# A change to a kernel

A Trainium2 kernel in Tile. Each change is traced through the code before it is run; then its result is given, and at the end why.

## The inputs

From the reference program:

~~~python
D_MODEL = 1024
BATCH = 1
SEQ = 512
DEPTH = 1
HEAD_DIM = 64
MOBA_HEADS = 8
NSA_HEADS = 8
NSA_GROUPS = 2
NSA_HPG = NSA_HEADS // NSA_GROUPS
N_HEADS_TOTAL = MOBA_HEADS + NSA_HEADS
MOBA_WIDTH = MOBA_HEADS * HEAD_DIM
NSA_WIDTH = NSA_HEADS * HEAD_DIM
NSA_KV_WIDTH = NSA_GROUPS * HEAD_DIM
MOBA_BLOCK = 256
MOBA_TOPK = 3
CMP_LEN = 32
CMP_STRIDE = 16
CMP_HIDDEN = 256
SEL_BLOCK = 64
SEL_TOPN = 16
WINDOW = 512
NUM_BUCKETS = 32
MAX_DISTANCE = 1024
Q_CHUNK = 64
EPS = 1e-6
NEG = -1e30
BIG = 1e30
SPLIT_SIZES = (MOBA_WIDTH, MOBA_WIDTH, MOBA_WIDTH, MOBA_WIDTH, NSA_WIDTH, NSA_KV_WIDTH, NSA_KV_WIDTH, NSA_KV_WIDTH, NSA_KV_WIDTH, NSA_KV_WIDTH, NSA_KV_WIDTH, 3 * NSA_HEADS, NSA_WIDTH, 2 * D_MODEL)
IN_WIDTH = sum(SPLIT_SIZES)
kernel_name = 'hybrid_moba_nsa_gated_block'
_drawn_inputs = setup_inputs
def setup_inputs(seed: int = 0) -> dict:
    key = jax.random.key(seed)
    ks = jax.random.split(key, 19)
    def normal(k, shape, s):
        return jax.random.normal(k, shape, jnp.float32) * s
    def gain(k, shape):
        return 1.0 + 0.1 * jax.random.normal(k, shape, jnp.float32)
    L = DEPTH
    flat = CMP_LEN * HEAD_DIM
    return {
        'x': normal(ks[0], (BATCH, SEQ, D_MODEL), 1.0),
        'norm_w': gain(ks[1], (L, D_MODEL)),
        'w_in': normal(ks[2], (L, D_MODEL, IN_WIDTH), D_MODEL ** -0.5),
        'q_norm_a': gain(ks[3], (L, HEAD_DIM)),
        'k_norm_a': gain(ks[4], (L, HEAD_DIM)),
        'q_norm_b': gain(ks[5], (L, HEAD_DIM)),
        'k_norm_cmp': gain(ks[6], (L, HEAD_DIM)),
        'k_norm_sel': gain(ks[7], (L, HEAD_DIM)),
        'k_norm_win': gain(ks[8], (L, HEAD_DIM)),
        'cmp_pos_k': normal(ks[9], (L, CMP_LEN, HEAD_DIM), 0.1),
        'cmp_w1_k': normal(ks[10], (L, flat, CMP_HIDDEN), flat ** -0.5),
        'cmp_w2_k': normal(ks[11], (L, CMP_HIDDEN, HEAD_DIM), CMP_HIDDEN ** -0.5),
        'cmp_pos_v': normal(ks[12], (L, CMP_LEN, HEAD_DIM), 0.1),
        'cmp_w1_v': normal(ks[13], (L, flat, CMP_HIDDEN), flat ** -0.5),
        'cmp_w2_v': normal(ks[14], (L, CMP_HIDDEN, HEAD_DIM), CMP_HIDDEN ** -0.5),
        'rel_bias': normal(ks[15], (NUM_BUCKETS, N_HEADS_TOTAL), 0.5),
        'w_branch_a': normal(ks[16], (L, MOBA_WIDTH, D_MODEL), MOBA_WIDTH ** -0.5),
        'w_branch_b': normal(ks[17], (L, NSA_WIDTH, D_MODEL), NSA_WIDTH ** -0.5),
        'w_out': normal(ks[18], (L, D_MODEL, D_MODEL), D_MODEL ** -0.5),
    }
def setup_inputs(seed=0):
    import zlib
    import numpy as np
    out = dict(_drawn_inputs(seed))
    spreads = {}
    factors = {'norm_w': 3.103,
     'q_norm_a': 8.0,
     'k_norm_a': 8.0,
     'q_norm_b': 8.0,
     'k_norm_cmp': 8.0,
     'k_norm_sel': 8.0,
     'k_norm_win': 8.0,
     'cmp_pos_k': 8.0,
     'cmp_pos_v': 7.002}
    for name, (base, spread) in spreads.items():
        noise = np.random.default_rng([zlib.crc32(name.encode()), seed]).standard_normal(out[name].shape)
        drawn = base * np.exp(spread * noise) if base else spread * noise
        out[name] = jnp.asarray(drawn.astype(out[name].dtype))
    for name, factor in factors.items():
        out[name] = (out[name] * factor).astype(out[name].dtype)
    return out
~~~

## The kernel

This version passes the check below. Parts that the changes do not touch are left out, as marked.

~~~python
import heapq
import itertools
from collections import deque
from contextlib import ExitStack
import numpy as np
import concourse.bass as bass
import concourse.tile as tile
from concourse import mybir
from concourse._compat import with_exitstack
F32 = mybir.dt.float32
F32R = mybir.dt.float32r
AF = mybir.ActivationFunctionType
ALU = mybir.AluOpType
AX = mybir.AxisListType
S = 512
D = 1024
DH = 64
P = 128
NT = S // P
KT = D // P
NEG = -1e30
EPS = 1e-6
TW = 640
NG = 16
C32 = 32
CMPH = 256
COFF, NCST = {}, 0
for _n, _w in (("ident", P), ("ii", DH), ("cmask", NT * C32), ("rowv", NT), ("hmask", 2), ("pos", 32), ("w2", 256)):
# ... lines 29 to 37 stand in the diff
DX = 6.5e3
DSUM = 6.5e3
NRAW = 6
SCRATCH = 2048
NWARM = 44
LAT = 60
SHARE_A = 1.0
SHARE_F = 1.1
# ... lines 46 to 50 left out
QA, KA_, VA, ZA, QB, KC, VC, KSL, VSL, KWN, VWN, GB, ZB, GM = (
# ... lines 52 to 65 left out
def tok_layout():
    lay, n = {}, 0
    for name, cols in tok_pieces().items():
        kk = WT // len(cols)
# ... lines 70 to 73 left out
def hybrid_kernel(ctx: ExitStack, tc: tile.TileContext, x, x0, xT, wtok, wchan, wgate, gains, w1,
                  relone, wbr, wout, consts, out):
    nc = tc.nc
    cp = ctx.enter_context(tc.tile_pool(name="cp", bufs=1))
    wp = ctx.enter_context(tc.tile_pool(name="wp", bufs=NW))
    pg = ctx.enter_context(tc.tile_pool(name="pg", bufs=2, space=bass.MemoryType.PSUM))
    pss = ctx.enter_context(tc.tile_pool(name="pss", bufs=2, space=bass.MemoryType.PSUM))
    pst = ctx.enter_context(tc.tile_pool(name="pst", bufs=3, space=bass.MemoryType.PSUM))
    pso = ctx.enter_context(tc.tile_pool(name="pso", bufs=1, space=bass.MemoryType.PSUM))
    drp = ctx.enter_context(tc.tile_pool(name="drp", bufs=1, space=bass.MemoryType.DRAM))
# ... lines 84 to 86 left out
    def nm(s):
        uid[0] += 1
        return f"{s}{uid[0]}"
    now = [0.0]
    heap, seq = [], itertools.count()
    free = {"A": 1900.0, "D": 0.0, "P": 800.0, "Q": 400.0}
    OUT = {"A": 105, "D": 85, "P": 30}
    done, marked = {}, {}
    ap_ = ctx.enter_context(tc.tile_pool(name="att", bufs=NATT))
    sp = ctx.enter_context(tc.tile_pool(name="sp", bufs=2))
    RES = {"g": (pg, 2), "s": (pss, 2), "t": (pst, 3), "o": (pso, 1), "sb": (sp, 3), "gmt": (sp, 3), "nraw": (sp, 2),
           "ph": (sp, 3), "P": (sp, 2), "p0": (sp, 2), "T": (sp, 2), "pf": (sp, 2)}
    held = {k: [] for k in RES}
# ... lines 100 to 107 left out
    def cd(n):
        return 65 + 1.045 * n
# ... lines 110 to 113 left out
    def either(n):
        return {"d": cd(n), "P": cg(n)}
    def ends(k, t, n):
        t = max(t, free[k.upper()])
# ... lines 118 to 121 left out
    class Chain:
        def __init__(c, t=None, held=False):
            c.t = now[0] if t is None else t
            c.q = deque()
            c.held = held
        def start(c, t):
            c.t, c.held = t, False
            if c.q:
                c.push()
        def push(c):
            heapq.heappush(heap, (c.t, next(seq), c))
        def do(c, cost, fn, frees=None, slot=None):
            c.q.append((cost, fn, frees, slot))
            if len(c.q) == 1 and not c.held:
                c.push()
            return c
        def mark(c, *names):
            def f():
                for n in names:
                    done[n] = c.t
                    for fn in marked.pop(n, ()):
# ... lines 143 to 145 left out
        def after_mark(name, fn):
            if name in done:
                fn()
            else:
                marked.setdefault(name, []).append(fn)
        def call(c, fn):
            return c.do(None, fn)
        def step(c):
            cost, fn, frees, slot = c.q[0]
            if slot:
                t = room(slot)()
                if t is None:
                    waiters[slot].append(c)
# ... lines 159 to 163 left out
            if cost is None:
                fn()
            else:
                end, k = min((ends(k, c.t, n), k) for k, n in cost.items())
                if k in lock:
                    lock[k] = end
                free[k.upper()] = end
                c.t = end + OUT[k.upper()] + LAT
                fn(ENG[k])
            if frees is not None:
# ... lines 174 to 177 left out
        def ready(c):
            return None if c.q or c.held else c.t
    def dma(dst, src, n, t=None):
        nc.sync.dma_start(out=dst, in_=src)
        free["Q"] = max(free["Q"], (now[0] if t is None else t) + 1000) + max(450, n * P / 360)
        return free["Q"] + 1000
    def run_until(t):
        now[0] = max(now[0], t)
        while heap and heap[0][0] <= now[0]:
            heapq.heappop(heap)[2].step()
    def alloc(tag, name, shape=(P, 512), dt=F32):
        pool, n = RES[tag]
        t = pool.tile(list(shape), dt, name=nm(name), tag=tag, bufs=n)
        keep.append(t)
        h = held[tag]
        if len(h) >= n:
            h.remove(min((z for z in h if z[0] is not None), key=lambda z: z[0]))
        owner[id(t)] = o = [None, tag]
        h.append(o)
        return t
    def psum(tag, name, dt=F32):
        return alloc(tag, name, dt=dt)
    def release(t, when=None):
        o = owner[id(t)]
        o[0] = now[0] if when is None else when
# ... lines 203 to 206 left out
    def room(*tags):
        def f():
            r = 0.0
            for tag in tags:
                if len(held[tag]) >= RES[tag][1]:
                    t = [z[0] for z in held[tag] if z[0] is not None]
# ... lines 213 to 227 left out
    class Stream:
        def __init__(w, raws, bufs, hi, lo):
            w.raws, w.bufs, w.mk_hi, w.mk_lo = raws, bufs, hi, lo
            w.raw, w.out, w.chain, w.i, w.loaded, w.freed = {}, {}, {}, 0, 0, 0
        def load(w, force=False):
            i = w.loaded
            if i < len(w.raws) and i - w.freed < (NRAW if force else w.bufs):
                src, n = w.raws[i]
                t = wp.tile([P, WT], F32, name=nm("wr"), tag="wraw", bufs=NRAW)[:, :n]
                w.raw[i] = t, dma(t, src, 4 * n)
                w.loaded += 1
        def used(w):
            w.freed += 1
            while w.loaded < len(w.raws) and w.loaded - w.freed < w.bufs:
                w.load()
        def split(w, upto):
            while len(w.chain) < min(upto, len(w.raws)):
# ... lines 245 to 253 left out
                def f(e, hi=hi, raw=raw):
                    if e is nc.scalar:
                        e.copy(hi, raw)
                    else:
                        e.tensor_scalar(hi, raw, 1.0, 1.0, op0=ALU.mult, op1=ALU.mult)
                c.do({"A": ca(n), "P": 78 + n}, f).mark((w, 0, i))
                c.do(either(n), lambda e, hi=hi, lo=lo, raw=raw: e.tensor_sub(lo, raw, hi.bitcast(F32))).mark((w, 1, i))
                c.call(w.used)
        def take(w, n, width):
            w.split(w.i + n)
            r = []
            for i in range(w.i, w.i + n):
                hi, lo = w.out.pop(i)
# ... lines 267 to 270 left out
    def mm3(dst, sts, mvs, rows=1, start=True, stop=True, again=False):
        n = len(sts)
        cost = cm(dst.shape[-1]) * rows
        for k in range(0, n, rows):
            ks = range(k, k + rows)
            cs = {id(z[2]): z[2] for i in ks for z in (sts[i], mvs[i]) if z[2]}.values()
# ... lines 277 to 284 left out
    hh = cp.tile([P, KT, S], F32R, name="hh")
    hl = cp.tile([P, KT, S], F32R, name="hl")
# ... lines 287 to 300 left out
    R = cp.tile([P, S], F32, name="R")
# ... lines 302 to 314 left out
    def rsqrt_mean(c, dst, ss, n, w, parts=P):
        v = (lambda z: z() if callable(z) else z)
        c.do({"D": 70}, lambda e: e.tensor_scalar(v(ss), v(ss), 1.0 / n, EPS, op0=ALU.mult, op1=ALU.add))
        c.do({"p": 430 + 150 * w}, lambda e: e.tensor_tensor(v(dst), v(ss), mhalf[:parts, :w], op=ALU.pow))
    def att(name, dt=F32R):
        return ap_.tile([P, 512], dt, name=nm(name), tag="a")
    first = alloc("P", "x0", (P, 1280))
    w8 = first[:, S:S + KT]
    xts = [first[:, :S]] + [att("x", F32) for _ in range(1, KT)]
# ... lines 324 to 326 left out
    now[0] = 700.0
    xat[0] = dma(first[:, :S + KT], x0, 2080)
    pw = pg.tile([P, 512], F32, name="pw", tag="g")
    for _ in range(NWARM):
        nc.tensor.matmul(pw[:, :P], warm[:, :1].to_broadcast([P, P]), warm[:, :1].to_broadcast([P, P]), start=True,
                         stop=True)
    def x_split(k):
# ... lines 334 to 336 left out
        c.do({"d": 666}, lambda e: e.scalar_tensor_tensor(hl[:, k, :], xts[k], w, hh[:, k, :].bitcast(F32),
                                                          op0=ALU.mult, op1=ALU.subtract),
             first if k == KT - 1 else None).mark(f"xl{k}")
    sq_sum = att("sq", F32)
    sums = Chain(0.0)
    def x_square(k):
        c, b = Chain(xat[k] + XQ), {}
        def f(e):
            b["t"] = alloc("gmt", "xsq") if k else sq_sum
            e.activation(b["t"], xts[k], AF.Square)
        def add():
# ... lines 348 to 352 left out
        c.do({"A": ca(512)}, f, None, "gmt" if k else None).call(add)
    rx_todo = []
    def with_rx(fn):
        if "rx" in done:
            fn()
        else:
            rx_todo.append(fn)
    def x_rms():
        yield need("sq")
        yield room("o")
        ps = psum("o", "pss")
# ... lines 364 to 367 left out
        c.do({"D": 70}, lambda e: e.tensor_scalar(rx, ps[:, :NT], 1.0 / D, EPS, op0=ALU.mult, op1=ALU.add), ps)
        c.do({"p": 1030}, lambda e: e.tensor_tensor(rx, rx, mhalf[:, :NT], op=ALU.pow))
        c.mark("rx").call(lambda: [fn() for fn in rx_todo])
# ... lines 371 to 373 left out
    def x_diag(c):
        c.call(lambda: setattr(c, "t", max(c.t, done["ident"])))
        c.do({"p": 160}, lambda e: e.tensor_scalar(nrx, rx, -1.0, 1.0, op0=ALU.mult, op1=ALU.mult))
        rh, rl = (cp.tile([P, NT], dt_, name=n_) for n_, dt_ in (("rxh", F32R), ("rxl", F32)))
        c.do({"p": 160}, lambda e: e.tensor_scalar(rh, rx, 1.0, 1.0, op0=ALU.mult, op1=ALU.mult))
        c.do({"D": 70}, lambda e: e.tensor_sub(rl, rx, rh.bitcast(F32)))
        for r in (rh.bitcast(F32), rl):
            d = att("dg")
            dg.append(d)
# ... lines 383 to 387 left out
    def x_rows():
        yield need("dg")
        yield room("t")
        ps = psum("t", "prx")
        for i in range(2):
            nc.tensor.matmul(ps, onesr, dg[i], start=(i == 0), stop=(i == 1))
        yield cm(S) * 2
        Chain(now[0] + 230).do({"A": 478}, lambda e: e.copy(R, ps), ps).mark("R")
    tlay, _ = tok_layout()
    cnames = list(chan_pieces())
    def tok_tiles(name):
        i0, nt, n, kk = tlay[name]
        return [(wtok[i0 + i][:, :kk * n], kk * n) for i in range(nt)]
    def chan_tiles(name):
        return [(wchan[cnames.index(name), i], 512) for i in range(2)]
    ORDER_T = ("v", "qk0", "kc", "qk1", "vc", "kb", "qb", "vb", "za0", "za1", "za2", "za3", "zb0", "zb1", "zb2", "zb3")
# ... lines 404 to 410 stand in the diff
    def operand(p_, w, j):
        s_ = wsum[w]
        return {1: lambda: quads(w)[0, j], 2: lambda: quads(w)[1, j], 4: lambda: quads(w)[3, j], 5: lambda: s_[0, j], 6: lambda: s_[1, j],
                3: lambda: s_[2, j], 7: lambda: s_[3, j]}[p_]()
    def sum_weights():
        flat = lambda z: z.rearrange("j p n -> (j p n)").rearrange("(r n) -> r n", n=2048)
        jobs = []
        for i in range(3):
            (a11, a12, a21, a22), (s1, s2, s4, s3) = ([flat(z[k]) for k in range(4)] for z in (quads(i), wsum[i]))
            jobs.append((((s1, a21), (s3, a21), (s2, a11), (s4, a12)), ((s1, a22), (s3, a11), (s2, s1), (s4, s2))))
        def copy(t, z):
            Chain(t).call(lambda: nc.scalar.dma_start(out=z[0], in_=z[1], max_dma_last_dim=2048))
        def add(t, z):
            for r in range(2):
                Chain(t + DSUM * r).call(lambda r=r: nc.gpsimd.dma_start(
                    out=z[0][r * 64:r * 64 + 64], in_=z[1][r * 64:r * 64 + 64], accum_op=ALU.add, max_dma_last_dim=2048))
        for i in range(3):
# ... lines 428 to 435 stand in the diff
            tiles += [(operand(p_, 0, j), 512) for p_ in (1, 2)] + last4 + [(operand(p_, 0, j), 512) for p_ in (5, 6, 3, 7)]
            last4 = [(operand(4, 0, j), 512)]
    tiles += last4
    for j in range(4):
        for p_ in (1, 2, 5, 6, 3, 7):
            tiles.append((operand(p_, 1, j), 512))
        tiles += [(wbr[j, 1], 512), (operand(4, 1, j), 512), (wbr[j + 4, 1], 512)]
    for p_, c in [(p_, c) for p_ in (1, 2) for c in range(2)] + [(p_, c) for c in range(2) for p_ in (5, 6, 3, 7, 4)]:
        tiles += [(operand(p_, 2, 2 * c + i), 512) for i in range(2)]
    from_att = set()
    for n_ in ORDER_T:
        if n_ in tlay and tlay[n_][1] == KT:
            o_ = sum(len(tok_tiles(z)) if z in tlay else 2 for z in ORDER_T[:ORDER_T.index(n_)])
            from_att |= set(range(o_, o_ + KT, 2))
    W = Stream(tiles, NRAW - 1, lambda i: att("wh") if i in from_att else wp.tile([P, WT], F32R, name=nm("wh"), tag="whi"),
               lambda i: att("wl") if i in from_att else wp.tile([P, WT], F32R, name=nm("wl"), tag="wlo"))
    W1 = Stream([(w1[kv, q], 512) for kv in range(2) for q in range(8)], 1, lambda i: att("vh"), lambda i: att("vl"))
    def ahead(f):
        W.split(W.i + min(4, int(f * 4 + 0.8)))
    def gemm_tok(name, emit, tags="gggg"):
        _, nt, n, kk = tlay[name]
# ... lines 457 to 471 left out
    def more(n, used):
        i = W.i
        while i < W.i + n:
            used += i not in from_att
            if used > NW:
# ... lines 477 to 481 left out
        ps = [psum(tag, "pgf") for tag in tags]
# ... lines 483 to 500 left out
        ps = psum("g", "pgc")
# ... lines 502 to 513 left out
    def split(ch, dst, src, frees=None):
        ch.do({"A": ca(256)}, lambda e: e.copy(dst[:, :, 0, :], val(src)))
        ch.do(either(256), lambda e: e.tensor_sub(dst[:, :, 1, :], val(src), dst[:, :, 0, :].bitcast(F32)), frees)
    def norm(ch, dst, ps, t, H, gi):
        b, n = {}, H * DH
        out = dst.bitcast(F32)[:, :n].rearrange("p (h d) -> p h d", d=DH)
        def f0(e):
            b["t"] = alloc("nraw", "nraw", (P, 8, DH))
            b["raw"] = b["t"][:, :H]
            b["ss"], b["r"] = (sp.tile([P, 8], F32, name=nm(z), tag=z, bufs=4)[:, :H] for z in ("nss", "nr"))
# ... lines 524 to 526 left out
        ch.do({"D": cd(n)}, lambda e: e.reduce_sum(b["ss"], out, axis=AX.X))
# ... lines 528 to 538 left out
    def proj_norm(name, gi, tags="gggg"):
        toks[name] = [None] * NT
        def emit(t, ps):
            toks[name][t] = att(name, F32)
            ch = Chain(now[0] + 230)
            if name == "kb":
                e_ = sp.tile([P, 24], F32, name=nm("ge"), tag="ge", bufs=4)
                ch.do({"A": 164}, lambda e: e.activation(e_, ps[:, 256:280], AF.Exp, scale=nrx[:, t:t + 1]))
            norm(ch, toks[name][t], ps, t, 4 if name == "kb" else 8, gi)
            if name == "kb":
                def g1(e):
                    e.tensor_scalar_add(e_, e_, 1.0)
                    e.reciprocal(gate[:, :, t], e_)
                ch.do({"D": 300}, g1)
            ch.mark(f"{name}.{t}")
        yield from gemm_tok(name, emit, tags)
    def proj_v(name, outs, first=False):
        for o in outs:
            toks[o] = [None] * NT
        def emit(t, ps):
            ch = Chain(now[0] + 230)
            for i, o in enumerate(outs):
                toks[o][t] = att(o)
                dst, src, r = hl4(toks[o][t]), ps[:, 256 * i:256 * i + 256].rearrange("p (h d) -> p h d", d=DH), rx[:, t:t + 1]
                ch.do({"A": 358}, lambda e, dst=dst, src=src, r=r: e.activation(dst[:, :, 0, :], src, AF.Copy, scale=r))
                ch.do({"D": 396}, lambda e, dst=dst, src=src, r=r: e.scalar_tensor_tensor(
                    dst[:, :, 1, :], src, r, dst[:, :, 0, :].bitcast(F32), op0=ALU.mult, op1=ALU.subtract),
# ... lines 566 to 572 left out
    def bias_rows():
        yield room("P")
        rt = alloc("P", "rt", (P, TW))
        yield need("oh")
        yield room("t")
        ps = psum("t", "pR")
        nc.tensor.matmul(ps, *oh, start=True, stop=True)
        yield cm(S)
        c = Chain(now[0] + 230)
        c.do({"p": 142}, lambda e: e.memset(rt[:, S:], NEG))
        c.do({"D": 598}, lambda e: e.tensor_copy(rt[:, :S], ps), ps)
# ... lines 584 to 587 left out
        c.call(f)
    def load_bias(h):
        T = alloc("T", "T")
        row = rtab[0, h:h + 1, :]
        t = dma(T, bass.AP(tensor=row.tensor, offset=row.offset + P - 1,
                           ap=[[16 * TW - P // NG, NG], [-1, P // NG], [1, S]]), 2048)
        return T, t
    xws = {}
    def compress_w(kv):
        st = xws[kv] = []
        b = {}
        def emit(ps):
            ch = Chain(now[0] + 230)
            for g in range(2):
                for l in range(2):
                    v = lambda z, g=g, l=l: z[g * 64:(g + 1) * 64, :].rearrange("p (j l) -> p l j", l=2)[:, l, :]
                    def f(e, g=g, l=l, v=v):
                        if not g and not l:
                            b["X"] = alloc("gmt", "X", (P, 2, 256))
                        e.tensor_mul(b["X"][64 * l:64 * l + 64, g, :], v(ps), v(R))
                    ch.do({"D": 335}, f, ps if g and l else None, None if g or l else "gmt")
            for i8 in range(2):
                XW = att("XW", F32).rearrange("p (i g c) -> p i g c", g=2, c=C32)
                ch.do({"p": 140}, lambda e, XW=XW: e.memset(XW[:, :, :, 31:32], 0.0))
                for g in range(2):
                    ch.do(either(248), lambda e, XW=XW, g=g, i8=i8: e.tensor_tensor(
                        XW[:, :, g, 0:31], b["X"][:, g, :].rearrange("p (c i) -> p i c", i=8)[:, :, i8:i8 + 31],
                        pos[:, kv, 8 * i8:8 * i8 + 8].unsqueeze(2).to_broadcast([P, 8, 31]), op=ALU.add),
# ... lines 616 to 623 left out
    def compress_h(kv):
        yield need(f"xw{kv}")
        st = xws[kv]
# ... lines 627 to 648 left out
        ch = Chain(now[0] + 230)
        ch.do({"A": 160}, lambda e: e.activation(t1, u, AF.Square))
        ch.do({"D": 200}, lambda e: e.tensor_scalar(t1, t1, 0.044715, 1.0, op0=ALU.mult, op1=ALU.add))
        ch.do({"D": 200}, lambda e: e.tensor_mul(t1, t1, u))
        ch.do({"A": 200}, lambda e: e.activation(t1, t1, AF.Tanh, scale=0.7978845608028654))
        ch.do({"D": 200}, lambda e: e.scalar_tensor_tensor(t1, t1, 1.0, u, op0=ALU.add, op1=ALU.mult), ub)
# ... lines 655 to 658 left out
            ch.do({"D": 600}, lambda e: e.tensor_copy(
                G, t1.rearrange("p (q c) -> p q c", c=C32).unsqueeze(2).to_broadcast([P, 4, 4, C32])))
# ... lines 661 to 664 left out
        ps = psum("t", "pk2")
# ... lines 666 to 673 left out
        ch = Chain(now[0] + 230)
        ch.do({"D": 135}, lambda e: e.tensor_scalar_mul(kr, ps[:64, :64], 0.5), ps)
        ch.do({"A": 220}, lambda e: e.activation(sq, kr, AF.Square, accum_out=ss))
        rsqrt_mean(ch, r, ss, DH, 1, 64)
        ch.do({"D": 135}, lambda e: e.scalar_tensor_tensor(kh[:, 0, :], kr, r, gn[:64, 3, :], op0=ALU.mult,
                                                           op1=ALU.mult))
        ch.do({"D": 135}, lambda e: e.tensor_copy(kh[:, 1, :], kh[:, 0, :]))
# ... lines 681 to 686 left out
        ch = Chain(now[0] + 230).do({"A": 130}, lambda e: e.copy(kcs[:, :, 0, :], kp))
        ch.do({"D": 132}, lambda e: e.tensor_sub(kcs[:, :, 1, :], kp, kcs[:, :, 0, :].bitcast(F32)), pt).mark("cmpk")
# ... lines 689 to 691 left out
        ps = psum("t", "pv2")
# ... lines 693 to 702 left out
        ch = Chain(now[0] + 230)
        ch.do({"D": 200}, lambda e: e.tensor_scalar_mul(vr, ps[:, :P].rearrange("p (g d) -> p g d", g=2), 0.5), ps)
        split(ch, vh, vr)
        for g in range(2):
            ch.do({"D": 335}, lambda e, g=g: e.tensor_mul(
                vz[g], vh[:, g].rearrange("p s d -> p (s d)").bitcast(F32).unsqueeze(1).to_broadcast([P, 2, P]),
                hmask.unsqueeze(2).to_broadcast([P, 2, P])))
# ... lines 710 to 728 left out
            c.do({"D": 602}, lambda e, r=r, z=z: e.tensor_sub(z[64:128, :], pt[64 * r:64 * r + 64, :], z[0:64, :].bitcast(F32)),
                 pt if r else None)
# ... lines 731 to 741 left out
            c.do({"D": 602}, lambda e, r=r, ks=ks, kx=kx: e.tensor_sub(
                kx[0:64, :], pt[64 * r:64 * r + 64, :], ks[0:64, :].bitcast(F32)), pt if r else None)
# ... lines 744 to 753 left out
    class Unit:
        def __init__(u, q, ks, v, T, gate, first, last, before=None, after=None):
# ... lines 756 to 759 left out
        def stats(u):
            if u.st is None:
                u.st = sp.tile([P, 3, NT], F32, name=nm("sst"), tag="sst", bufs=4)
            return u.st
        def start(u):
            yield room("P")
            u.pb = alloc("P", "P", (P, 1280))
        def qk(u, b):
# ... lines 768 to 770 left out
            T, tt = u.T()
# ... lines 772 to 792 left out
        def bias(u, c, b, sps, frees, T, last=False):
            z, L, st = {}, P * (b + 1), u.stats()
# ... lines 795 to 802 left out
        def soft(u, c, b, z):
            L, st = P * (b + 1), u.st
# ... lines 805 to 813 left out
            c.do({"P": 315 + 0.834 * L}, lambda e: e.tensor_scalar(pv(), pv(), st[:, 2, b:b + 1], g, op0=ALU.mult,
                                                                   op1=ALU.mult))
# ... lines 816 to 835 left out
                ch.do({"D": cd(w)}, lambda e: e.tensor_sub(z["w"][1], pt[:, :w], z["w"][0].bitcast(F32)), pt)
# ... lines 837 to 872 left out
        ch = Chain(now[0] + 230)
# ... lines 874 to 893 left out
    def moba_units():
        us, qs, ks = [], [], [[], []]
        for h in range(8):
            box = {}
            def pre(h=h, box=box):
# ... lines 899 to 904 left out
                yield room("T")
                box["T"] = load_bias(h)
            u = Unit(lambda h=h: qs[h], lambda h=h: ks[h % 2][h // 2], lambda h=h: heads(f"v{h // 4}", h % 4),
                     lambda box=box: box["T"], None, True, True, None, lambda o, h=h: o_out(o, "a", h))
            us.append((pre, u))
        return us
    both, kbox = [], ([], [])
    def nsa_units(g):
        us = []
        box = {"q": [], "k": kbox[g], "c": []}
        def pre0():
            yield toks_of("kb")
            if not g:
                both.extend(att("kf").rearrange("p (i b c) -> p i b c", i=2, b=2) for _ in range(2))
# ... lines 919 to 925 left out
            sc = alloc("sb", "sc", (P, 4, NT, C32))
# ... lines 927 to 937 left out
                c.do({"D": 200}, lambda e, sv=sv, i=i: e.tensor_add(sc[:, i], sv[:, :, 0, :], cmask))
                c.do({"D": 200}, lambda e, sv=sv, i=i: e.tensor_add(sc[:, i], sc[:, i], sv[:, :, 1, :]), sps)
            cc = c
            m = sp.tile([P, 16], F32, name=nm("cm"), tag="cm")
            s3 = sc.rearrange("p i b c -> p (i b) c")
            bc = lambda z: z.unsqueeze(2).to_broadcast([P, 16, C32])
            den = sp.tile([P, 16], F32, name=nm("cd"), tag="cd")
            d4 = den.rearrange("p (i b) -> p i b", b=NT)
            z = {}
            gc = gate[:, 12 * g:12 * g + 12, :].rearrange("p (i k) b -> p i k b", k=3)
            cc.do({"D": 600}, lambda e: e.reduce_max(m, s3, axis=AX.X))
            cc.do({"d": 600}, lambda e: e.tensor_sub(s3, s3, bc(m)))
            cc.do({"A": 520}, lambda e: e.activation(s3, s3, AF.Exp))
            cc.do({"D": 600}, lambda e: e.reduce_sum(den, s3, axis=AX.X))
            cc.do({"D": 75}, lambda e: e.reciprocal(den, den))
            cc.do({"D": 80}, lambda e: e.tensor_mul(d4, d4, rowv.unsqueeze(1).to_broadcast([P, 4, NT])))
            cc.do({"D": 80}, lambda e: e.tensor_mul(d4, d4, gc[:, :, 0, :]))
            def f(e):
                z["t"] = alloc("gmt", "pc", (P, NT, 4, C32))
                e.tensor_mul(z["t"].rearrange("p b i c -> p i b c"), sc, d4.unsqueeze(3).to_broadcast([P, 4, NT, C32]))
            cc.do(either(512), f, sc, "gmt")
            box["pcs"] = [att("pcs").rearrange("p (b i s c) -> p b i s c", b=NT, i=2, s=2) for _ in range(2)]
# ... lines 960 to 965 left out
            yield room("T")
            box["T", 0] = load_bias(8 + 4 * g)
        def pre1():
# ... lines 969 to 971 left out
            for j in range(2):
# ... lines 973 to 978 left out
                ch = att("ch")
                box["c"].append((ch, Chain(now[0] + 230).do({"A": 478, "D": 600}, lambda e, ch=ch, pt=pt: copy_on(
                    e, ch, pt.bitcast(F32)), pt)))
        for i in range(4):
            h = 4 * g + i
            for br in range(2):
                def before(o, i=i):
# ... lines 986 to 988 left out
                    yield cm(S)
                def pre(i=i, h=h, br=br):
                    if i == 0 and br == 0:
                        yield from pre0()
                    elif br == 0:
                        yield room("T")
                        box["T", i] = load_bias(8 + h)
                    if i == 0 and br == 1:
                        yield from pre1()
                u = Unit(lambda i=i: box["q"][i], lambda br=br: box["k"][br], lambda br=br: heads("vb", 2 * br + g),
                         lambda i=i: box["T", i], gate[:, 3 * h + 1 + br, :], br == 0, br == 1,
                         before if br == 1 else None, lambda o, h=h: o_out(o, "b", h))
                if br:
                    lead = us[-1][1]
                    lead.mate, u.p0 = u, True
                    lead.both = lambda: (both[g], box["k"][1][2])
                us.append((pre, u))
        return us
    def attention():
        units = moba_units() + nsa_units(0) + nsa_units(1)
        pres = [p() for p, _ in units]
        pend, over = {}, set()
        def drain(m):
            if m in pend:
                yield pend.pop(m)
            yield from pres[m]
            over.add(m)
        def poll(m):
            while True:
                v = pend.pop(m, None) or next(pres[m], None)
                if v is None:
                    over.add(m)
# ... lines 1021 to 1025 left out
                if t is None or t > now[0]:
# ... lines 1027 to 1049 left out
        done["att"] = now[0]
    def zgate(m, j):
        z = zs[m, j] = att("zs", F32)
        def emit(ps):
            b = {}
            def f(e):
                b["t"] = alloc("gmt", "th")
                e.activation(b["t"], z, AF.Tanh, scale=0.5)
            ch = Chain(now[0] + 230).do({"D": 602}, lambda e: e.tensor_mul(z, ps, R), ps)
            ch.do({"A": ca(512)}, f, None, "gmt")
            ch.do({"d": 602}, lambda e: e.scalar_tensor_tensor(z, b["t"], 1.0, z, op0=ALU.add, op1=ALU.mult),
                  lambda: b["t"])
            ch.mark(("zs", m, j)).call(lambda: y_try((m, j)))
        yield from gemm_chan(f"z{m}{j}", emit)
    gms, pa = {}, {}
    def gmgate(j):
        t = att("gm", F32)
# ... lines 1067 to 1074 stand in the diff
        c, d = Chain(held=True), Chain(held=True)
        c.do(either(256), lambda e: e.tensor_sub(ta[:, h[0]], x1[:, h[0]], x1[:, h[1]]))
        c.do(either(256), lambda e: e.tensor_add(ta[:, h[1]], x2[:, h[1]], ta[:, h[0]]))
        c.call(lambda: d.start(c.t))
        d.do(either(256), lambda e: e.tensor_sub(tb[:, h[0]], x2[:, h[1]], x1[:, h[1]]))
        d.do(either(256), lambda e: e.tensor_sub(tb[:, h[1]], ta[:, h[1]], x2[:, h[0]]))
        return c, d
    def hi_lo(c, z, hi, lo, neg):
        n = z.shape[-1]
        if neg:
            c.do({"A": 93 + ca(n)}, lambda e: e.activation(hi, z, AF.Copy, scale=-1.0))
            c.do({"d": cd(n)}, lambda e: e.scalar_tensor_tensor(lo, z, -1.0, hi.bitcast(F32), op0=ALU.mult, op1=ALU.subtract))
# ... lines 1087 to 1091 left out
    def xrows(k):
        return xT[(k - 1) * P:k * P, :] if k else x0[:, :S]
    def t1_try(k):
        if "zall" in done and ("ta", k) in done:
            T1[k].start(max(done["zall"], done["ta", k]))
    def x_again(ks):
        h = (slice(0, 256), slice(256, 512))
        for k in ks:
            xs = []
            for i in range(2):
                t = att("xa", F32)
                c = Chain(dma(t, xrows(k + 4 * i), 2048))
                c.do({"A": 613}, lambda e, t=t, k=k, i=i: e.activation(t, t, AF.Copy, scale=wcol[:, k + 4 * i:k + 4 * i + 1]))
                xs.append((t, c))
            (x1, c1), (x2, c2) = xs
            ta, tb = att("ta", F32), att("tb", F32)
            t2, hi, lo = (att("th") for _ in range(3))
            c, d = x_sums(x1, x2, ta, tb)
            c.mark(("ta", k)).call(lambda k=k: t1_try(k))
            hi_lo(c, ta[:, h[1]], t2[:, h[0]], t2[:, h[1]], 1)
            TX[2, k] = t2[:, h[0]], t2[:, h[1]], c
            hi_lo(d, tb, hi, lo, 0)
            for n_ in range(2):
                TX[n_ + 3, k] = hi[:, h[n_]], lo[:, h[n_]], d
            T1[k] = Chain(held=True)
            hi_lo(T1[k], ta[:, h[0]], hh[:, k, h[1]], hl[:, k, h[1]], 0)
            TX[1, k] = hh[:, k, h[1]], hl[:, k, h[1]], T1[k]
            c2.call(lambda c=c, c1=c1, c2=c2, t=now[0] + DX * (k - ks[0]): c.start(max(c1.t, c2.t, t)))
    def gate_pair(w, j):
        t1, t2 = att("gm", F32), att("gm", F32)
        h = (slice(0, 256), slice(256, 512))
        raw = lambda k0, s: [(hh[:, k0 + k, s], hl[:, k0 + k, s], None) for k in range(4)]
        ps, ch, b = {}, {}, {}
        def run(p_, z_, first):
            ws = W.take(1, P)
            W.split(W.i + 4)
            if first:
                tag = dict(a="s", b="t", c="t")[z_]
# ... lines 1130 to 1136 left out
        def act(z_, name, col):
            def f(e):
                if name == "c1":
                    b["u"] = alloc("gmt", "cu")
                elif name == "c5":
                    b["v"] = alloc("gmt", "c5")
# ... lines 1143 to 1145 left out
        def end(k, t, c, scale):
            c.do({"A": ca(512)}, lambda e: e.activation(t, t, AF.Tanh, scale=scale))
            if w == 0:
                z = pa[k]
                c.do(dict(d=cd(512)), lambda e: e.scalar_tensor_tensor(z, t, 1.0, z, op0=ALU.add, op1=ALU.mult))
            gms[w, k] = pa[k] if w == 0 else t, c
        def one():
# ... lines 1153 to 1155 left out
            ch["c"] = c = Chain(held=True)
            c1.call(lambda t=now[0] + 230: c.start(max(t, c1.t)))
            c.do({"D": cd(256)}, lambda e: e.tensor_add(t1[:, h[0]], b["c1"], ps["c"][:, :256]), lambda: ps["c"])
        def two():
# ... lines 1160 to 1169 left out
            c.call(lambda: setattr(c, "t", max(c.t, t)))
            c.do({"D": cd(256)}, lambda e: e.tensor_add(t1[:, h[1]], b["u2"], ps["b"][:, :256]), lambda: ps["b"])
            c.call(lambda: release(b["u"], c.t))
# ... lines 1173 to 1175 left out
            ch["c22"] = Chain(now[0] + 230).do({"D": cd(256)}, lambda e: e.tensor_add(t2[:, h[1]], b["c5"], ps["a"][:, :256]),
                                               lambda: b["v"])
        def three():
            yield ch["c22"].ready
            yield from run(4, "a", False)
            d = Chain(now[0] + 230).do({"D": cd(256)}, lambda e: e.tensor_mul(t2[:, h[0]], ps["a"][:, :256], R[:, h[0]]), lambda: ps["a"])
# ... lines 1182 to 1184 left out
    def branch_a(j):
        ws = W.take(1, P)
        yield need(*((("y", "a", k) for k in range(4))))
        yield room("g")
        ps = psum("g", "pbr")
        i = 0
        for c in mm3(ps, ws, [yhl["a", k] for k in range(4)]):
            yield c
# ... lines 1193 to 1198 stand in the diff
        ws = W.take(1, P)
        yield need(*((("y", "ab"[w], k) for k in range(4))))
        yield room("g")
        ps = psum("g", "pbr")
        i = 0
        for c in mm3(ps, ws, [yhl["ab"[w], k] for k in range(4)]):
            yield c
# ... lines 1206 to 1208 left out
        g, gc = gms[w, j]
        ch = Chain(held=True)
        gc.call(lambda t=now[0] + 230: ch.start(max(t, gc.t)))
        return ch.do({"D": 602}, lambda e: e.scalar_tensor_tensor(g, g, 1.0, ps, op0=ALU.add, op1=ALU.mult), ps)
    def load_consts():
        c = Chain(dma(ident, consts[:, :P], 512))
        c.do({"P": 547}, lambda e: e.tensor_copy(identr, ident)).mark("ident")
        dma(gn, bass.AP(tensor=gains.tensor, offset=gains.offset, ap=[[0, P], [1, 6 * DH]]), 1536)
        o = alloc("P", "oh", (64, TW))
        c = Chain(dma(o, relone, 4 * TW))
        oh.extend((att("rel")[:64, :P], att("oh")[:64, :]))
        c.do({"A": ca(P)}, lambda e: e.copy(oh[0], o[:, :P]))
        c.do({"A": ca(512)}, lambda e: e.copy(oh[1], o[:, P:]))
        c.do({"D": cd(P)}, lambda e: e.tensor_sub(oh[0][32:64, :], o[32:64, :P], oh[0][32:64, :].bitcast(F32)), o).mark("oh")
        t = dma(cst[:, P:], consts[:, P:], 2000)
        c = Chain(t)
        for i, k in ((0, 1), (2, 3), (2, 4), (2, 5)):
            c.do({"D": 102}, lambda e, i=i, k=k: e.scalar_tensor_tensor(gn[:, k, :], gn[:, i, :], 0.125, gn[:, k, :], op0=ALU.mult,
                                                                        op1=ALU.mult))
    def gemms():
# ... lines 1229 to 1236 left out
        yield from zgate("a", 0)
        yield from zgate("a", 1)
        yield from zgate("a", 2)
        yield from zgate("a", 3)
        yield from zgate("b", 0)
        yield from zgate("b", 1)
        yield from zgate("b", 2)
# ... lines 1244 to 1259 stand in the diff
        for j in PAIRS:
            one, two, three = gate_pair(0, j)
            yield from one
            yield from prev
            yield from two
            prev = three
        yield from prev
        fs = {}
        ms = [None] * 8
        def merge(j):
            ch = yield from branch(1, j)
            g0, g1, a, b = gms[0, j][0], gms[1, j][0], att("mh"), att("ml")
            ch.do(either(512), lambda e: e.tensor_add(g0, g0, g1))
            fs[j] = g0, ch.mark(("m", j))
            w_ = 256 if j < 4 else 512
            ch.do({"A": ca(w_)}, lambda e: e.copy(a[:, :w_], g0[:, :w_]))
            ch.do(either(w_), lambda e: e.tensor_sub(b[:, :w_], g0[:, :w_], a[:, :w_].bitcast(F32)))
            ms[j] = a, b, ch
            if j >= 4:
                m_sums(j - 4, fs)
        for j in range(4):
            one, two, three = gate_pair(1, j)
# ... lines 1282 to 1285 left out
            if j == 3:
                for t in range(0, NT, 2):
                    yield room("P")
                    xp = alloc("P", "xr", (P, 1280))
# ... lines 1290 to 1295 left out
    def m_sums(k, fs):
        (x1, _), (x2, cx) = fs[k], fs[k + 4]
        h = (slice(0, 256), slice(256, 512))
        ta, tb = att("ma", F32), att("mb", F32)
        ts = [(z, att("mh"), att("ml")) for z in (ta, tb)]
        c, d = x_sums(x1, x2, ta, tb)
        for n_ in range(2):
            hi_lo(c, ta[:, h[n_]], ts[0][1][:, h[n_]], ts[0][2][:, h[n_]], n_)
        hi_lo(d, tb, ts[1][1], ts[1][2], 0)
# ... lines 1305 to 1307 left out
        for n_ in range(4):
            _, hi, lo = ts[n_ // 2]
            mt[n_ + 1, k] = hi, lo, (c, d)[n_ // 2], 256 * (n_ % 2)
    def last(ms, xr):
        for t in range(NT):
            xr[t, 1] = att("xr", F32)
            dma(xr[t, 1], x[t * P:(t + 1) * P, 512:], 2048)
        def st(p_, t):
# ... lines 1316 to 1320 left out
            for k in range(4):
                hi, lo, ch, o = mt[{5: 1, 6: 2, 7: 3, 4: 4}[p_], k]
                z = slice(o + t * P, o + (t + 1) * P)
                r.append((hi[:, z], lo[:, z], ch))
            return r
        ps, rd = {}, {}
        tags = {("a", 0): "ss", ("a", 1): "tt", ("b", 0): "to", ("c", 0): "to", ("b", 1): "gg", ("c", 1): "gg"}
        def add(c, z_, t, r, half, end=False, free=False):
            xv = xr[r, half][:, c * 256:(c + 1) * 256]
            src = ps[z_, c, t]
            ch = Chain(now[0] + 230).do({"D": 335}, lambda e: e.scalar_tensor_tensor(
                xv, src[:, :256], -0.25 if half else 0.25, xv, op0=ALU.mult, op1=ALU.add), src if free else None)
            if end:
                ch.call(lambda: dma(out[r * P:(r + 1) * P, (c + 2 * half) * 256:(c + 2 * half + 1) * 256], xv, 1024))
            return ch
        rest = ((5, "b", True), (6, "a", False), (3, "b", False), (7, "a", False), (4, "a", False))
        for c, p_, z_, first in ([(c, *z) for z in ((1, "a", True), (2, "c", True)) for c in range(2)] +
                                 [(c, *z) for c in range(2) for z in rest]):
            ws = W.take(2, 256)
            for t in range(2):
# ... lines 1341 to 1346 left out
                yield from mm3(ps[z_, c, t][:, :256], st(p_, t), ws, start=first, again=not first)
                W.split(W.i + 4 + 2 * t)
                r, half, end, free = {1: (t, 0, False, False), 5: (t + 2, 1, False, False), 6: (t + 2, 0, False, False),
                                      3: (t + 2, 0, True, True), 7: (t + 2, 1, True, False), 2: (t, 0, True, True),
                                      4: (t, 1, True, True)}[p_]
                rd[z_, c, t] = add(c, z_, t, r, half, end, free)
# ... lines 1353 to 1355 left out
    class Run:
        def __init__(r, gen, share):
            r.gen, r.share, r.vt, r.wait, r.live = gen, share, 0.0, lambda: 0.0, True
    Chain(xat[0]).do({"p": 100}, lambda e: e.tensor_copy(wcol, w8))
    W.bufs += 1
# ... lines 1361 to 1363 left out
        load_x(k)
    W.load()
    W.bufs -= 1
    for k in range(KT):
        x_split(k)
        x_square(k)
    Chain(XR).call(load_consts)
    sum_weights()
# ... lines 1372 to 1377 stand in the diff
        ok = ([r for r, w in ws if w is not None and w + MARGIN <= now[0]] or
              [r for r, w in sorted(((r, w) for r, w in ws if w is not None and w <= now[0]), key=lambda z: z[1])[:1]])
# ... lines 1380 to 1385 stand in the diff
        low = min(q.vt for q in ok if q is not r) if len(ok) > 1 else r.vt
# ... lines 1387 to 1400 stand in the diff
    dist = S - 1 - i
    bucket = np.where(dist < 16, dist, 16 + (dist[:, None] >= edges[None, 1:]).sum(1))
    onehot = (np.arange(32)[:, None] == bucket[None, :]).astype(np.float32)
    ident = np.eye(P, dtype=np.float32)
    ii = np.concatenate([np.eye(64, dtype=np.float32)] * 2, 0)
    t = np.arange(NT)[None, :] * P + np.arange(P)[:, None]
    c = np.arange(C32)
# ... lines 1408 to 1410 left out
    return onehot, dict(ident=ident, ii=ii, cmask=cmask.reshape(P, -1), rowv=rowv, hmask=hmask)
def _layout(inp):
    f = {k: np.asarray(v) for k, v in inp.items()}
    w_in = f["w_in"][0]
    lay, n = tok_layout()
    wtok = np.zeros((n, P, WT), np.float32)
    for name, cols in tok_pieces().items():
        i0, nt, m, kk = lay[name]
        wtok[i0:i0 + nt, :, :kk * m] = w_in[:, cols].reshape(nt, kk, P, m).transpose(0, 2, 1, 3).reshape(nt, P, kk * m)
    ch = lambda w: w.reshape(-1, 4, P, P).transpose(0, 2, 1, 3).reshape(-1, P, 4 * P)
    wchan = np.stack([ch(w_in[:, c:c + P]) for c in chan_pieces().values()])
    wgate = w_in[:, GM:].reshape(2, 4, P, 2, 2, 4, P).transpose(3, 4, 0, 5, 2, 1, 6).reshape(2, 4, 4, P, 512)
# ... lines 1423 to 1429 left out
    wbr = np.stack([np.concatenate([ch(f[k][0][:, j * P:(j + 1) * P]) for k in ("w_branch_a", "w_branch_b")], 0)
                    for j in range(8)])
    wo = f["w_out"][0].reshape(2, 2, 2, P, 2, 2, 256).transpose(4, 0, 5, 1, 3, 2, 6).reshape(4, 4, P, 512)
    onehot, cd = _consts()
    cd.update(pos=posT.reshape(P, -1), w2=w2.reshape(P, -1))
    d = dict(x=f["x"][0], xT=f["x"][0].T[P:],
             x0=np.concatenate([f["x"][0].T[:P], f["norm_w"][0].reshape(KT, P).T], 1), wtok=wtok, wchan=wchan, wgate=wgate, gains=gains, w1=w1,
             relone=np.tile(np.concatenate([np.tile(f["rel_bias"], 8), onehot], 1), (2, 1)), wbr=wbr, wout=wo,
             consts=np.concatenate([cd[k] for k in COFF], 1))
    return {k: np.ascontiguousarray(v) for k, v in d.items()}
_ORDER = ["x", "x0", "xT", "wtok", "wchan", "wgate", "gains", "w1", "relone", "wbr", "wout", "consts"]
def kernel(**inputs):
    import concourse.bacc as bacc
    from concourse.bass_utils import run_bass_kernel_spmd
# ... lines 1444 to 1446 left out
    for name in _ORDER:
        a = lay[name]
        arrays[f"in_{name}"] = a
        args.append(nc.dram_tensor(f"in_{name}", a.shape, mybir.dt.from_np(a.dtype), kind="ExternalInput").ap())
    args.append(nc.dram_tensor("out_y", (S, D), F32, kind="ExternalOutput").ap())
# ... lines 1452 to 1454 left out
    return r.results[0]["out_y"].reshape(1, S, D)
~~~

## The check

Each version is built for the chip and then run in the instruction-level simulator with its race detector on. The run must end, and the outputs must be finite and agree with the reference within bounds. A version can fail by a data race, a semaphore race, a deadlock, NaN or inf, wrong values, a read of memory that it has not written, or a refusal by the build. The simulator fills memory that was never written with NaN and refuses most reads of bytes that still belong to an earlier tile. Tile gives a tile its slot at its first write; tiles of one tag take their slots in the order in which the code first writes them, while other ready work may be reordered; a deadlock over slots is found when the kernel is built.

## Change 1, to the kernel above

~~~diff
--- before.py
+++ after.py
@@ -29,9 +29,9 @@
     COFF[_n] = (NCST, _w)
     NCST += _w
 POFF = [0, 128, 384, 768]
-WT = 560
-NATT = 46
-NW = 5
+WT = 512
+NATT = 43
+NW = 8
 AHEAD = 8
 TSUM = 176e3
 NORMAL = (0,)
@@ -404,7 +404,10 @@
     tiles = []
     for n_ in ORDER_T:
         tiles += tok_tiles(n_) if n_ in tlay else chan_tiles(n_)
-    tiles += [(wbr[j, 0], 512) for j in range(8)]
+    for j in NORMAL:
+        tiles += [(wgate[0, 2 * a + i, j], 512) for a in range(2) for i in range(2)]
+    for j in (*NORMAL, *(j + 4 for j in NORMAL), *(j for j in range(8) if j % 4 not in NORMAL)):
+        tiles.append((wbr[j, 0], 512))
     wsum = [drp.tile([4, 4, P, 512], F32, name=nm("wsum")) for _ in range(3)]
     def quads(w):
         return wgate[w] if w < 2 else wout
@@ -428,8 +431,6 @@
             for k in range(4):
                 copy(TSUM + 4 * DSUM * (3 * i) + 3 * DSUM * k - 0 * i, jobs[i][0][k])
                 add(TSUM + 4 * DSUM * (3 * i) + 3 * DSUM * k + DSUM, jobs[i][1][k])
-    for j in NORMAL:
-        tiles += [(wgate[0, 2 * a + i, j], 512) for a in range(2) for i in range(2)]
     last4 = []
     for j in range(4):
         if j not in NORMAL:
@@ -1067,8 +1068,7 @@
         def emit(ps):
             c = Chain(now[0] + 230).do({"D": 602}, lambda e: e.tensor_mul(t, ps, R), ps)
             c.do({"A": ca(512)}, lambda e: e.activation(t, t, AF.Tanh, scale=0.5))
-            c.do(dict(d=cd(512)), lambda e: e.scalar_tensor_tensor(pa[j], t, 1.0, pa[j], op0=ALU.add, op1=ALU.mult))
-            gms[0, j] = pa[j], c
+            gms[0, j] = t, c
         yield from gemm_chan(None, emit)
     def x_sums(x1, x2, ta, tb):
         h = (slice(0, 256), slice(256, 512))
@@ -1193,6 +1193,13 @@
             if not callable(c):
                 i += 1
                 ahead(i / 4)
+        if j % 4 in NORMAL:
+            g, gc = gms[0, j]
+            pa[j] = g
+            ch = Chain(held=True)
+            gc.call(lambda t=now[0] + 230: ch.start(max(t, gc.t)))
+            ch.do({"D": 602}, lambda e: e.scalar_tensor_tensor(g, g, 1.0, ps, op0=ALU.add, op1=ALU.mult), ps)
+            return
         z = pa[j] = att("pa", F32)
         Chain(now[0] + 230).do({"A": 478, "D": 602}, lambda e: copy_on(e, z, ps), ps)
     def branch(w, j):
@@ -1244,16 +1251,18 @@
         yield from zgate("b", 3)
         xr = {}
         ms = []
-        x_again((0, 1))
-        for j in range(8):
-            yield from branch_a(j)
-        x_again((2, 3))
         for j in NORMAL:
             yield from gmgate(j)
             yield from gmgate(j + 4)
         done["zall"] = now[0]
-        for k in range(4):
-            t1_try(k)
+        x_again((0, 1))
+        for j in NORMAL:
+            yield from branch_a(j)
+            yield from branch_a(j + 4)
+        for j in range(8):
+            if j % 4 not in NORMAL:
+                yield from branch_a(j)
+        x_again((2, 3))
         yield need("att")
         PAIRS = [j for j in range(4) if j not in NORMAL]
         prev = ()
@@ -1372,6 +1381,10 @@
     now[0] = 3500.0
     A, F, C, X = Run(attention(), SHARE_A), Run(gemms(), SHARE_F), Run(cmp(), SHARE_C), Run(x_rms(), 100.0)
     runs = [X, A, F, C]
+    idle = []
+    import collections
+    idw = collections.Counter()
+    names = {id(A): "A", id(F): "F", id(C): "C", id(X): "X"}
     while any(r.live for r in runs):
         live = [r for r in runs if r.live]
         ws = [(r, r.wait()) for r in live]
@@ -1380,6 +1393,13 @@
         if not ok:
             ts = [w for _, w in ws if w is not None] + ([heap[0][0]] if heap else [])
             assert ts, "every stream waits"
+            idle.append((now[0], max(min(ts)-now[0],0)))
+            if now[0] > 5000:
+                for q_, g_ in (("F", F), ("A", A)):
+                    fr = g_.gen; st = []
+                    while fr is not None and hasattr(fr, "gi_frame") and fr.gi_frame is not None:
+                        st.append((fr.gi_frame.f_code.co_name, fr.gi_frame.f_lineno)); fr = fr.gi_yieldfrom
+                    if st: idw[int(now[0] // 10000) * 10, q_, *st[-2:]] += max(min(ts)-now[0], 0)
             run_until(min(ts))
             continue
         r = min(ok, key=lambda q: q.vt)
@@ -1387,14 +1407,23 @@
         v = next(r.gen, None)
         if v is None:
             r.live = False
+            print("END", names[id(r)], round(now[0]/1000,1))
         elif callable(v):
             r.wait = v
         else:
             r.wait = lambda: 0.0
             r.vt = max(r.vt, low - LAG) + v / r.share
             run_until(now[0] + v)
+    import collections
+    h = collections.Counter()
+    for a, b in idle: h[int(a // 10000)] += b
+    print("idle/10us", {k * 10: round(v) for k, v in sorted(h.items())}, "sum", round(sum(h.values())))
+    for k_, v_ in sorted(idw.items()):
+        if v_ > 150: print("   idle", round(v_), k_)
+    print("FEND", now[0])
     while heap:
         run_until(heap[0][0])
+    print("ALLEND", now[0]/1000, {k:round(v/1000,1) for k,v in free.items()})
 def _consts():
     i = np.arange(S)
     edges = np.array([16, 21, 27, 35, 46, 59, 77, 99, 128, 166, 216, 280, 363, 470])
~~~

### Trace

1. The hunks in diff order.
 - Constants: `WT` 560→512, `NATT` 46→43, `NW` 5→8. These size tags `wraw`, `whi`, `wlo` and `a`, the DRAM layout of `wtok`, and `kk` per token piece.
 - Stream list: the four `wgate[0, ..]` tiles of `NORMAL` move ahead of `wbr`, and `wbr` is reordered.
 - `gmgate`: the product with `pa[j]` goes, and `gms[0, j] = t, c`.
 - `branch_a`: a new path for j = 0 and 4 multiplies PSUM tag `g` into the gate tile.
 - `gemms`: `gmgate` comes first, then `done["zall"]`, then `x_again((0, 1))`; the loop of `t1_try` is removed.
 - The rest is counters and prints in the scheduling loop.

2. Does the stream order still equal the take order? With `NORMAL = (0,)`, the list after `ORDER_T` is `wgate[0,0,0]`, `wgate[0,1,0]`, `wgate[0,2,0]`, `wgate[0,3,0]`, then `wbr[0,0]`, `wbr[4,0]`, `wbr[1,0]`, `wbr[2,0]`, `wbr[3,0]`, `wbr[5,0]`, `wbr[6,0]`, `wbr[7,0]`. The calls are `gmgate(0)`, `gmgate(4)`, then `branch_a` of 0, 4, 1, 2, 3, 5, 6, 7. The transpose in `_layout` gives the second index as 2·(column half)+(K half), so the first two tiles are columns of block 0 and the next two of block 4. Every take meets its own tile. The pair tiles follow at the same index in that list as before, since 4+8 tiles stand in either order.

3. `WT = 512`: is any tile wider? The wide piece is `kb`, 256 columns plus 24 gates (`ps[:, 256:280]`). Its `kk = WT // len(cols)` was 2 and is now 1. 512-column pieces keep 1 and 256-column pieces keep 2. `_layout` writes `:kk * m` = 280 columns, and `tok_tiles` reads `wtok[i0 + i][:, :kk * n]` with the same values. All other tiles are 512 wide, so nothing exceeds 512.

4. `kb` now has eight tiles if `tok_layout` gives `KT / kk`; that line is left out, but the reshape `(nt, kk, P, m)` forces 8·1. Then `tlay[n_][1] == KT` holds and `from_att` takes every second `kb` tile. `o_` is summed over the same `tok_tiles`, so the indices agree. Four `kb` tiles go to tag `a` and four to `whi`/`wlo`, and NW = 8 holds four easily. The `gemm_tok` body is left out; it is already generic over `kk` = 1 and 2.

5. Space per partition. `a`: −3·2048 = −6144. `wraw`: 6·(2048−2240) = −1152. `whi` and `wlo`: 2·(8·2048 − 5·2240) = +10368. Net growth is 3072 bytes. The total cannot be formed because many `cp` tiles are left out, so the remaining space is unknown.

6. `T1` overwrites `hh[:, k, h[1]]`. Can it start before the last full read of `hh`? The full reads are the projections, `zgate` and `gmgate`, all emitted by `yield from` before `done["zall"] = now[0]`. `x_again((0, 1))` comes after that line, so each T1 write is later in the code than those matmuls and Tile orders it behind them.

7. The loop `for k in range(4): t1_try(k)` is gone. Does some T1 stay held? In `x_again` the call `c.mark(("ta", k)).call(lambda k=k: t1_try(k))` runs once ("ta", k) is marked. At that moment "zall" is already in `done` for all four k, so the condition holds and `T1[k].start` runs. `c` is held until `c2.call` starts it, and that happens only in a later `step`, so `T1[k]` exists by then. Nothing remains held.

8. The new path in `branch_a`. `gms[0, 0]` and `gms[0, 4]` are set inside `emit` of `gmgate`, before `branch_a` runs. `gc.call(...)` follows tanh in that chain, then `ch.start` runs and the step `(g + 1) * ps` is emitted, releasing `ps`. It is a VectorE instruction with one SBUF and one PSUM input and an SBUF output. The Trainium skill's PSUM page allows at most one tensor input from PSUM, so it is legal. The closures over `g`, `ps` and `ch` are locals of one call.

9. Is the arithmetic unchanged? Before: `pa = (tanh + 1) * pa` with `pa` copied from PSUM. Now: `g = (tanh + 1) * ps`, the same product. `merge(0)` and `merge(4)` read `gms[0, j][0]`, which is this `g`, updated in place. The add is on the chain returned by `branch(1, j)`, after `need("att")` and whole pair loops, while the product is emitted when its chain gets its turn right after `branch_a`. `gate_pair(0, j)` reads `pa[k]` only for j = 1, 2, 3 and k = j, j+4, all allocated in the other path.

10. Sum tiles in DRAM: could a `wsum` read now be emitted before its `add`? Order rests on the modelled clock: the first set's last `add` half is at 176000 + 11·6500 = 247500. The reads of `operand(5, 0, 1)` are prefetched during the `branch_a` calls, which need all of `("y", "a", k)`; earlier they were prefetched after more of those calls. The shift is about two channel GEMMs at most if moba is the bound, and nothing if PE is. The clock at that point is not printed. The projection GEMMs (about 30 blocks of 24 passes of 512 columns) plus interleaved attention suggest a time well past the sums. This is open, but narrow.

11. Slots of tag `a`: 43 instead of 46. Could a DMA into `xa` sit on the SP queue waiting for a slot that only later loads release? At the first `x_again` two gate tiles are now live that were not; it brings 14 more, of which 3 per k persist. At the second, eight product tiles live in both versions, and the old temporary gate tiles vanish. Early on, `kb` now adds eight short-lived tiles (`wh`, `wl` for four). `att` has no host-side `room` check, so the count decides, and many allocations are left out. No printed line shows a cycle.

12. Debug code: `idle`, `idw`, `st`, `h`, `fr` are new locals. Nested functions that use `h` or `st` bind their own. `prev = ()` gives an iterator without `gi_frame`, and `hasattr` ends the walk. Keys are ints, strings and tuples in fixed places, so sorting works. The prints change no instruction.

13. Weighing: order, indices, values and held chains close. The riskiest new access is the T1 write over `hh`, closed by `done["zall"] = now[0]` standing after both `gmgate` calls and before `x_again`. What remains possible is a slot deadlock from 43 slots, ranked first among risks, then the 3072 bytes of growth, then the early `wsum` read. None is shown by the printed lines, so the forecast is a pass, with a deadlock as the main alternative.

Verdict before the run: it passes the check (chance of passing: 64 in 100).

### Result

The version deadlocked.

~~~text
DeadlockException: Deadlock detected!
Tile wr1432_5718 (needed by I-5719, InstDMACopy from kernel.py::181) is waiting for a slot of tag 'wraw' of pool 'wp' (bufs=6); all of that tag's slots are held by wr1414_5605, wr1416_5616, wr1420_5635, wr1424_5667, wr1427_5679, wr1430_5701.
Tile ml1403_5572 (needed by I-5666, InstTensorTensor from kernel.py::1089) is waiting for a slot of tag 'a' of pool 'att' (bufs=43); all of that tag's slots are held by gm1406_5575, ma1400_5569, mb1401_5570, mh1297_5096, mh1306_5142, mh1310_5146, mh1312_5148, mh1343_5308, mh1352_5355, mh1356_5359, mh1358_5361, mh1389_5520, mh1398_5567, mh1402_5571, ml1298_5097, ml1307_5143, ml1311_5147, ml1313_5149, ml1344_5309, ml1353_5356, ml1357_5360, ml1359_5362, ml1390_5521, ml1399_5568, pa1051_4068, pa1102_4237, pa1124_4314, th1130_4322, th1131_4323, th1137_4331, th1138_4332, th966_3767, th967_3768, th97 [cut]
If the tiles on a line above must be live at the same time, raise bufs= for their tag or give some of them another tag.
  line 1481, in kernel: with tile.TileContext(nc, schedule_with_timeline_sim=True) as tc:
~~~

## Trying a fix

`ml1403`, written by the `tensor_sub` I-5666, finds all 43 slots of tag `a` held; the cut list shows gm, ma, mb, mh, ml, pa and th tiles. `m_sums` allocates the mh/ml pairs kept in `mt`, so this is the merge stage, not the `xa` loads of step 11. `gate_pair(1, 3)` allocates `gm1406`, then its second gate tile, first written after ml1403. `three` waits for that write (`c22`); the later products hold the th tiles and weights. The waiting `wraw` DMA is likely downstream. `NATT` 46→43 set it off: this stage's tile demand is unchanged. A repair must restore three slots within the space. Lowering `NW` pays for them without shortening the lifetimes of operands still needed; 6 keeps the weight rings deeper than before.

~~~diff
--- before.py
+++ after.py
@@ -31,6 +31,6 @@
 POFF = [0, 128, 384, 768]
 WT = 512
-NATT = 43
-NW = 8
+NATT = 46
+NW = 6
 AHEAD = 8
 TSUM = 176e3
~~~

The merge stage regains the 46 slots with which the kernel passed. Against the failing version, tag `a` grows by 6144 bytes and the two rings shrink by 8192, leaving 1024 above the original. Six ring slots exceed the former five and the four that the alternating `kb` tiles need. Risks are an undisclosed space limit, a slot cycle from the two longer-lived gate tiles, and the early `wsum` read of step 10. A pass is likelier. Chance of passing: 76 in 100.

The patched version passed the check.

The run confirms that 46 slots of tag `a` with rings of six close the deadlock and fit; the patched version was not run on a chip. It cures the fault by giving back all three slots of tag `a`, and gives up two of the three ring slots that the change added. Both numbers moved in one run, so it does not show whether 46 slots with rings of eight would also have passed. "A repair must restore three slots" is unproven: 44 and 45 were not run. That I-5666 at line 1089 is a `tensor_sub`, the gate's write order and the products' hold on the th tiles were guesses at left-out lines.

## Why change 1 failed

The deciding rule comes from the text of the check: a tile takes its slot at its first write, tiles of one tag are first written in code order, and, as the message shows, a full tag makes the writer wait. The wait becomes a deadlock when the last uses of all holders wait on that write, directly or through other waits. `att` has no host-side `room` check, so the host code does not hold these lines within `NATT`; 46 slots were enough before the change, and 43 were not after it.

On a chip. The build stops while the instructions are being ordered, so no program exists and nothing reaches a chip.

The trace in hindsight. Step 11 went wrong. It asked the right question, but examined only the `x_again` calls, the early product tiles and `kb`, then ended with "No printed line shows a cycle". No step visited the live tiles of `merge` and `m_sums`, though `ms[j] = a, b, ch` and `mt[n_ + 1, k] = hi, lo` keep tiles for `last`.

The print was enough for a warning: eight tiles per pair, three pairs, plus `t2, hi, lo` for four k, make 36. `ma` and `mb`, their two inputs, the two waiting products and the next gate's two tiles bring 44 if all are live at once, against 43 slots and before any tile of a line left out. This is a sign of the pressure, not the list of holders. The remark that `att` has no host-side `room` check should have forced that count.

Step 11's own 14 tiles per `x_again` call and step 5's 3072 bytes recount correctly; in the patched version the growth is 1024. Step 13 ranked this risk first, yet still forecast a pass. Step 10's early `wsum` read, left open, raised nothing in the patched version. Step 12 holds: the patched version keeps the counters and prints, and passed.

To carry over. When a change lowers the `bufs` of a tag shared by many phases, count the live tiles at every phase that uses the tag, here above all the late one that accumulates results, including tiles still owed to a later reader, and not only around the lines that moved. Where the count reaches `bufs`, ask whether some holder can be released before the waiting write.
